# A change to a kernel

A Trainium2 kernel in raw Bass. Each change is traced through the code before it is run; then its result is given, and at the end why.

## The inputs

From the reference program:

~~~python
D_MODEL = 1024
BATCH = 1
SEQ = 256
DEPTH = 1
PLE_DIM = 256
CONV_WIDTH = D_MODEL // 2
CONV_HEADS = 8
CONV_K = 3
SGU_WIDTH = D_MODEL // 2
SGU_HEADS = 8
SGU_HEAD_DIM = SGU_WIDTH // SGU_HEADS
CHUNK = 128
MIX_WIDTH = CONV_WIDTH + SGU_WIDTH
IN_PROJ_WIDTH = 3 * CONV_WIDTH + 2 * SGU_WIDTH
N_GROUPS = 4
EXPERTS_PER_GROUP = 8
TOP_K_INNER = 2
D_EXPERT = D_MODEL // 2
EPS = 1e-6
CHUNK_2 = 64
CONV_DIM = D_MODEL // 2
CONV_WIDTH_2 = 31
N_HEADS = 8
HEAD_DIM = 64
ATT_DIM = N_HEADS * HEAD_DIM
QBLOCK = 128
D_FF = ((8 * D_MODEL + 3 * 256 - 1) // (3 * 256)) * 256
IN_COLS = 2 * CONV_DIM + 3 * ATT_DIM + 2 * D_MODEL
_drawn_inputs = setup_inputs
def setup_inputs(seed=0):
    out = dict(first_inputs(seed))
    for name, value in second_inputs(seed + 1).items():
        if name != "x":
            out[name + "_2"] = value
    return out
def setup_inputs(seed=0):
    import zlib
    import numpy as np
    out = dict(_drawn_inputs(seed))
    spreads = {}
    factors = {'b_group': 2.791,
     'b_router': 3.754,
     'g_ple': 6.17,
     'conv_ln_b_2': 5.093,
     'b_conv_branch_2': 2.992}
    for name, (base, spread) in spreads.items():
        noise = np.random.default_rng([zlib.crc32(name.encode()), seed]).standard_normal(out[name].shape)
        drawn = base * np.exp(spread * noise) if base else spread * noise
        out[name] = __import__('jax').numpy.asarray(drawn.astype(out[name].dtype))
    for name, factor in factors.items():
        out[name] = (out[name] * factor).astype(out[name].dtype)
    return out
~~~

## The kernel

This version passes the check below. Parts that the changes do not touch are left out, as marked.

~~~python
from contextlib import ExitStack
import numpy as np
import concourse.bass as bass
from concourse import mybir
F32 = mybir.dt.float32
R32 = mybir.dt.float32r
I32 = mybir.dt.int32
ALU = mybir.AluOpType
ACT = mybir.ActivationFunctionType
AX = mybir.AxisListType.X
M, ADD, SUB, MAX = ALU.mult, ALU.add, ALU.subtract, ALU.max
T = 256
D = 1024
NE = 32
CAP = 64
NP = NE // 2
# ... lines 17 to 47 left out
        self.earlier = None
# ... lines 49 to 51 left out
        later.earlier = self
        return later
    def at(self, *key):
        return self.sem, self.n[key if len(key) != 1 else key[0]]
    def up(self, *key):
        key = key if len(key) != 1 else key[0]
        assert self.earlier is None or self.earlier.done == len(self.earlier.keys), (key, self.earlier.keys)
        assert self.done < len(self.keys) and self.keys[self.done] == key, (key, self.keys[self.done:self.done + 1])
        self.done += 1
        return self.sem, 1
# ... lines 62 to 64 left out
    def up(self):
        self.n += 1
        return self.sem, 1
    def at(self):
        return self.sem, self.n
def build(nc, dr, out_ap):
    ctx = ExitStack()
    with ctx:
        def sem(name):
            return ctx.enter_context(nc.semaphore(name))
        def sig(name, keys):
            return Sig(sem(name), keys)
# ... lines 77 to 82 left out
        ones = ctx.enter_context(nc.sbuf_tensor("ones", [128, 3, 128], F32))
        flag = ctx.enter_context(nc.sbuf_tensor("flag", [128, 1], I32))
        gsq = ctx.enter_context(nc.sbuf_tensor("gsq", [128, 8], F32))
# ... lines 86 to 90 left out
        ps = [ctx.enter_context(nc.psum_tensor(f"ps{i}", [128, 512], F32)) for i in range(8)]
# ... lines 92 to 111 left out
        one, inv1024, inv512 = ones[:, 0, :], ones[:, 1, :], ones[:, 2, :]
# ... lines 113 to 131 left out
        WH = nc.alloc_sbuf_tensor_at("wh", [128, 8, 1024], R32, offset=ring_at + 16 * SLOT)
        WL = nc.alloc_sbuf_tensor_at("wl", [128, 8, 1024], R32, offset=ring_at + 24 * SLOT)
        pieces = [(key, j) for key in order if key[0] not in ("g", "u", "d") for j in range(2 if key == ("fdn", 5) else 4)]
        n_piece = {k: i for i, k in enumerate(pieces)}
        FIRST = n_piece[("pgate", 0), 0]
        P = ([("in1", 0, j) for j in range(4)] + [("in1", 1, i) for i in range(2)]
# ... lines 138 to 147 left out
        proj = sig("proj", P)
# ... lines 149 to 157 left out
        hi = sig("hi", range(len(pieces)))
        lo = sig("lo", range(len(pieces)))
# ... lines 160 to 172 left out
        def wh(i):
            return piece_view(WH[:, i % 8, :], pieces[i][0][0])
        def wl(i):
            return piece_view(WL[:, i % 8, :], pieces[i][0][0])
# ... lines 177 to 180 left out
        def last_in(k):
            return order[max(x for x in range(N1) if place[x][0] == k)]
# ... lines 183 to 185 left out
        def emptied(name, n):
            if name in ("g", "u"):
                return [gu.at(n // 2, name)]
            if name == "d":
                return [dn.at(n // 2, 1)]
            return [lo.at(max(i for i, (key, _) in enumerate(pieces) if key == (name, n)))]
        split_to = {"act": 0, "dve": 0}
        def split_hi(e, n):
            for i in range(split_to["act"], min(n, len(pieces))):
                (name, m), j = pieces[i]
                if i == 1:
                    e.wait_ge(l_second, 16)
                elif i == 2:
                    e.wait_ge(s_half, 16)
                elif (name, m) == ("pgate", 0):
                    e.wait_ge(*quarter("pgate", j))
                elif j == 0:
                    e.wait_ge(*loaded(name, m))
                if FIRST <= i < FIRST + 8 and i % 4 == 0:
                    for k in ((4, 6) if i % 8 < 4 else (5, 7)):
                        e.wait_ge(*emptied(*last_in(k))[0])
                elif i >= 8:
                    e.wait_ge(*freed_by(i - 8))
                e.activation(wh(i), raw_piece(i), ACT.Copy).then_inc(*hi.up(i))
            split_to["act"] = max(split_to["act"], min(n, len(pieces)))
        def split_lo(e, n):
            for i in range(split_to["dve"], min(n, len(pieces))):
                e.wait_ge(*hi.at(i))
                e.tensor_tensor(wl(i), raw_piece(i), wh(i), SUB).then_inc(*lo.up(i))
            split_to["dve"] = max(split_to["dve"], min(n, len(pieces)))
        def mm(e, o, l, r, first, final):
            return e.matmul(o, l, r, start=first, stop=final, skip_group_check=True)
        def three(e, out, name, n, j, xh, xl, ready=None, cn=8, sub=None, between=None):
            i = n_piece[(name, n), j]
            s = slice(sub * 128, sub * 128 + 128) if sub is not None else slice(0, 128)
            e.wait_ge(*hi.at(i))
            for c in range(cn):
                if ready is not None:
                    e.wait_ge(*ready.at(c))
                mm(e, out, wh(i)[:, c, s], xh[:, c, :], c == 0, False)
                mm(e, out, wh(i)[:, c, s], xl[:, c, :], False, False)
            if between is not None:
                between()
            e.wait_ge(*lo.at(i))
            for c in range(cn):
                k = mm(e, out, wl(i)[:, c, s], xh[:, c, :], False, c == cn - 1)
            k.then_inc(*proj.up(name, n, j if sub is None else 2 * j + sub))
        def four(e, outs, name, n, xh, xl, ready, first=None, at=None, rounded_rows=None):
            i0 = n_piece[(name, n), 0]
            for j in range(4):
                e.wait_ge(*hi.at(i0 + j))
                if first is None:
                    e.wait_ge(*lo.at(i0 + j))
            if first is not None:
                for c in range(8):
                    e.wait_ge(*first.at(c))
                    for j in range(4):
                        mm(e, outs[j], wh(i0 + j)[:, c, :], xh[:, c, :], c == 0, False)
                for j in range(4):
                    e.wait_ge(*lo.at(i0 + j))
                    for c in range(8):
                        mm(e, outs[j], wl(i0 + j)[:, c, :], xh[:, c, :], False, False)
                if at is not None:
                    at(e, 8)
            for c in range(8):
                if rounded_rows is not None:
                    for d in ([0, 1] if c == 0 else [c + 1] if c < 7 else []):
                        e.wait_ge(*rounded_rows.at(d))
                        for j in range(4):
                            mm(e, outs[j], wh(i0 + j)[:, d, :], xh[:, d, :], d == 0, False)
                            mm(e, outs[j], wl(i0 + j)[:, d, :], xh[:, d, :], False, False)
                e.wait_ge(*ready.at(c))
                for j in range(4):
                    if first is None and rounded_rows is None:
                        mm(e, outs[j], wh(i0 + j)[:, c, :], xh[:, c, :], c == 0, False)
                        mm(e, outs[j], wl(i0 + j)[:, c, :], xh[:, c, :], False, False)
                    k = mm(e, outs[j], wh(i0 + j)[:, c, :], xl[:, c, :], False, c == 7)
                    if c == 7:
# ... lines 264 to 269 stand in the diff
            vh, vl = (v[:, i0 % 8:i0 % 8 + 4, :].rearrange("p j (c n) -> p j c n", c=8) for v in (WH, WL))
            e.wait_ge(*hi.at(i0 + 3))
            for h, half in enumerate(halves):
                for c in half:
                    if ready is not None:
                        e.wait_ge(*ready.at(c))
                    mm(e, out, xh[:, c, sl], vh[:, :, c, :], c == halves[0][0], False)
                    mm(e, out, xl[:, c, sl], vh[:, :, c, :], False, False)
                if h == 0:
                    for x in range(4):
                        e.wait_ge(*lo.at(i0 + x))
                for c in half:
                    k = mm(e, out, xh[:, c, sl], vl[:, :, c, :], False, c == halves[-1][-1])
            k.then_inc(*proj.up(name, n, i))
        def mean(e, out, src, w, ready, key):
            n = len(ready)
            for c in range(n):
# ... lines 287 to 293 stand in the diff
            e.activation(dst, src, ACT.Sqrt, bias=eps[:, squared:squared + 1]).then_inc(*roots.up(key))
        def recip(e, key, dst):
            e.wait_ge(*roots.at(key))
            e.reciprocal(dst, dst).then_inc(*recips.up(key))
        vc, ac = Chain(sem("dve_steps")), Chain(sem("act_steps"))
# ... lines 299 to 301 left out
        l_quarter = {"g": ((l_xT, 48), (l_vec, 48), (l_xk, 64)), "u": ((l_cst, 48), (l_wr, 48), (l_pT, 48)),
                     "d": ((l_lb, 48), (l_bb, 160), (l_ws, 80)), "pgate": ((s_half, 32), (l_second, 32), (l_xT2, 32))}
# ... lines 304 to 325 left out
        made = sig("made", ["eps", "ones", "zpad", "gsq", "gpre"])
# ... lines 327 to 351 left out
        def x1_hi(e, n):
            for i in range(2):
                e.wait_ge(*x1.at(n, i))
                e.activation(X1H[:, i, n * 512:n * 512 + 512], XK[:, i, n * 512:n * 512 + 512],
                             ACT.Copy).then_inc(*x1_h.up(n, i))
# ... lines 357 to 366 left out
        def mixer_pe(e):
            def squares(cs):
                for c in cs:
                    e.wait_ge(*(sq0_p if c % 2 else sq0_v if c < 4 else sq0_a).at(c))
                    k = mm(e, ps[2][:, 0:256], inv1024, SQ0[:, c, :], c == 1, c == 6)
                    if c == 6:
                        k.then_inc(*means.up("r1"))
# ... lines 374 to 380 left out
            for j in range(4):
# ... lines 382 to 384 left out
                elif j == 2:
                    e.wait_ge(*roots.at("r1"))
# ... lines 387 to 437 left out
        def mixer_dve(e):
# ... lines 439 to 461 left out
            e.wait_ge(*recips.at("r1"))
            e.tensor_tensor(R2B, R1B, R1B, M).then_inc(*vc.up())
            for j in range(4):
                e.wait_ge(*proj.at("in1", 0, j))
# ... lines 466 to 472 left out
            for i in range(2):
                e.tensor_scalar(VG[:, i, :], VG[:, i, :], VM[:, i:i + 1], None, ADD).then_inc(*xc.up(i))
            split_lo(e, 14)
            for j in range(4):
                e.wait_ge(*proj.at("in1", 2, j))
# ... lines 478 to 486 left out
            for j in range(4):
                z = Z[:, j, 2:258]
                e.wait_ge(*proj.at("in1", 3, j))
# ... lines 490 to 493 left out
                for k in (1, 0):
                    e.wait_ge(*vc.at())
                    e.scalar_tensor_tensor(out=CR[:, j, :], in0=Z[:, j, k:k + 256], scalar=vcol("w_conv", 4 * k + j),
                                           in1=CR[:, j, :], op0=M, op1=ADD).then_inc(*vc.up())
# ... lines 498 to 501 left out
            def gated(j):
                e.wait_ge(*proj.at("in1", 4, j))
# ... lines 504 to 513 left out
            for j in range(4):
                mj = Z[:, j, 2:258]
                mx = mj.rearrange("p (i t) -> p i t", i=2)
                e.wait_ge(*sgu.at(j))
                e.wait_ge(*conv.at(j))
                e.scalar_tensor_tensor(out=mx[:, 0, :], in0=ps[3 + j][:, 0:128], scalar=vcol("g_sgu", j),
                                       in1=BB[:, j, :], op0=M, op1=ADD).then_inc(*vc.up())
                e.scalar_tensor_tensor(out=mx[:, 1, :], in0=ps[3 + j][:, 128:256], scalar=vcol("g_sgu", j),
                                       in1=BB[:, j, :], op0=M, op1=ADD).then_inc(*vc.up())
# ... lines 523 to 535 left out
        def out1_dve(e):
            g = vec[:, VEC["g_final"]:VEC["g_final"] + 8]
            e.tensor_tensor(gsq[:], g, g, M).then_inc(*vc.up())
            e.wait_ge(*vc.at())
            e.tensor_scalar(gsq[:], gsq[:], EPS, 1.0 / 1024, ADD, M).then_inc(*made.up("gsq"))
# ... lines 541 to 544 left out
            def part(n, i):
                x = XK[:, i, n * 512:n * 512 + 512]
                e.wait_ge(*proj.at("out1", n, i))
                e.tensor_tensor(x, x, ps[CB[2 * n + i]][:, :], ADD).then_inc(*x1.up(n, i))
# ... lines 549 to 560 left out
            e.tensor_tensor(R2, R2P[:, 0, :], R2P[:, 1, :], ADD).then_inc(*r2sum.up(0))
# ... lines 562 to 564 left out
        def mixer_act(e):
            e.preload_act_table_set("sqrt_and_others")
            e.wait_ge(l_vec, 16)
            for c in range(8):
                if c % 4 == 0:
                    e.wait_ge(l_xT2 if c else l_xT, 16)
                e.activation(XGH[:, c, :], XT[:, c, :], ACT.Copy, scale=vcol("g_mix", c)).then_inc(*xg_h.up(c))
# ... lines 572 to 575 left out
            e.wait_ge(*means.at("r1"))
# ... lines 577 to 591 left out
            for i in range(2):
                e.wait_ge(*proj.at("in1", 1, i))
# ... lines 594 to 604 left out
            for c in (0, 1, 4, 5, 6, 7, 2, 3):
                if c < 4:
                    e.wait_ge(*bgate.at(c))
                    e.activation(MIXH[:, c, :], CR[:, c, :], ACT.Copy).then_inc(*mix_h.up(c))
                else:
                    e.wait_ge(*mixed.at(c - 4))
                    e.activation(MIXH[:, c, :], Z[:, c - 4, 2:258], ACT.Copy).then_inc(*mix_h.up(c))
                split_hi(e, {0: 25, 1: 26, 2: 27}.get(c, 0))
        def out1_act(e):
            def copied(q):
                e.wait_ge(*turned.at(q))
                e.activation(XT[:, 2 * q:2 * q + 2, :].rearrange("p a b -> p (a b)"), ps[3 + q][:, :],
                             ACT.Copy).then_inc(*xT1_a.up(q))
# ... lines 618 to 640 left out
        at = [50]
# ... lines 642 to 646 left out
        def two(n):
# ... lines 648 to 697 left out
        def route_act(e):
# ... lines 699 to 704 left out
            for h in range(4):
# ... lines 706 to 709 left out
                e.activation(PP[:, 2 * h:2 * h + 2, :].rearrange("p a b -> p (a b)"), ps[PB[h]][:, :],
                             ACT.Copy).then_inc(*pp.up(h))
        def route_dve(e):
            def first_max(src, n, mx, eq, mn):
                i8 = ix8[:, 0:n].unsqueeze(1).to_broadcast([128, 2, n])
                e.tensor_reduce(mx, src, AX, ALU.max).then_inc(*vc.up())
                e.wait_ge(*vc.at())
                e.tensor_tensor(eq, src, mx.unsqueeze(2).to_broadcast([128, 2, n]), ALU.is_equal).then_inc(*vc.up())
# ... lines 718 to 722 left out
                e.tensor_tensor(eq, i8, mn.unsqueeze(2).to_broadcast([128, 2, n]), ALU.is_equal).then_inc(*vc.up())
# ... lines 724 to 726 left out
            for i in range(2):
                e.scalar_tensor_tensor(out=LG[:, i, :], in0=ps[3 + i][:, 0:36], scalar=R2[:, i:i + 1], in1=LB, op0=M,
                                       op1=ADD).then_inc(*logit.up(i))
# ... lines 730 to 738 left out
            for i in range(2):
                e.tensor_reduce(es[:, i, :], em[:, i].rearrange("p g e -> p e g"), AX, ADD).then_inc(*vc.up())
# ... lines 741 to 743 left out
            e.scalar_tensor_tensor(out=e2, in0=oh1, scalar=-1e30, in1=es, op0=M, op1=ADD).then_inc(*vc.up())
# ... lines 745 to 748 left out
            e.tensor_tensor(inb, oh1, oh2, ADD).then_inc(*vc.up())
# ... lines 750 to 757 left out
            e.scalar_tensor_tensor(out=pos, in0=ps[3][:, 0:64].rearrange("p (i e) -> p i e", i=2), scalar=1.0, in1=mk,
                                   op0=ADD, op1=M).then_inc(*vc.up())
            e.wait_ge(*vc.at())
            e.tensor_scalar(pos, pos, -1.0, None, ADD).then_inc(*slots.up(0))
# ... lines 762 to 764 left out
        def combine_dve(e):
            e.wait_ge(*egap.at(0))
            e.tensor_scalar(den, ex, 1.0, None, ADD).then_inc(*vc.up())
# ... lines 768 to 778 left out
            for i in range(2):
                e.scalar_tensor_tensor(out=inn[:, i, :], in0=oh2[:, i, :], scalar=w2[:, i:i + 1], in1=inn[:, i, :],
                                       op0=M, op1=ADD).then_inc(*vc.up())
# ... lines 782 to 979 left out
        def moe_dve(e):
# ... lines 981 to 989 left out
            def gathered(g):
                if g:
                    e.wait_ge(*gu.at(2 * g - 1, "u"))
                for k in range(4):
                    gain = vec[:, VEC["g_ffn"] + 2 * k:VEC["g_ffn"] + 2 * k + 2].unsqueeze(2).to_broadcast([128, 2, 256])
# ... lines 995 to 1019 left out
            def add(q, n):
                for z in (2 * n, 2 * n + 1):
# ... lines 1022 to 1025 left out
                    e.tensor_tensor(x, x, ps[zb(q, z)][:, :], ADD).then_inc(*acc.up(q, z))
# ... lines 1027 to 1033 left out
            for q in range(NP):
                if q == 1:
                    v = many(e)
                elif q == ASK:
# ... lines 1038 to 1042 left out
                if q + 1 < NP:
                    weighed(q + 1)
                if q % 2 == 0 and q + 2 < NP:
                    pick(q // 2 + 1)
                if q % 2 and q + 1 < NP:
                    gathered((q + 1) // 2)
                rest(q, 0)
                if q < NP - 1:
# ... lines 1051 to 1055 left out
            add(NP - 1, 1)
        def moe_act(e):
            for q in range(NP):
                if q == 1:
                    v = many(e)
                elif q == ASK:
                    over(e, v, over_act)
                e.wait_ge(*gu.at(q, "g"))
                e.wait_ge(*rw.at(q))
                if q:
                    e.wait_ge(*ctr.at(q - 1))
                e.activation(HD, ps[0][:, :], ACT.Silu, scale=RW[:, q % 2, 0:1]).then_inc(*silu.up(q))
                e.wait_ge(*ctr.at(q))
# ... lines 1069 to 1076 stand in the diff
                        e.wait_ge(*scat.at(q, 1))
                    elif q and not n:
                        e.wait_ge(*scat.at(q - 1, 3))
                    e.activation(parted(q, n)[0][:, :], ps[5 + n][:, :], ACT.Copy).then_inc(*yh.up(q, n))
        OV = [slot("d", 2 * ASK - 2 + r) for r in range(2)]
# ... lines 1082 to 1104 left out
        def over_pe(e):
# ... lines 1106 to 1118 left out
            for x in range(NE):
                if x:
                    e.wait_ge(*ov_h.at(x - 1, 3, 1))
                mm(e, ps[1][:, 0:256], ident[0:32, x:x + 1].to_broadcast([32, 128]), COT[0:32, :], True,
# ... lines 1123 to 1132 left out
                for j in range(8):
# ... lines 1134 to 1136 left out
                    elif x:
# ... lines 1138 to 1141 left out
        def over_dve(e):
            e.wait_ge(*dn.at(ASK - 1, 1))
            e.tensor_tensor(X1F, X1H[:, :, :], X1L[:, :, :], ADD).then_inc(*ov_in.up("sum"))
# ... lines 1145 to 1156 left out
            for x in range(NE):
# ... lines 1158 to 1166 left out
                for j in range(8):
# ... lines 1168 to 1170 left out
                    e.tensor_tensor(XT[:, j, :], XT[:, j, :], ps[4][:, 0:256], ADD).then_inc(*ov_y.up(x, j))
        def over_act(e):
            for x in range(NE):
                for j in range(4):
                    for z, key in enumerate("gu"):
# ... lines 1176 to 1178 left out
                        elif x:
# ... lines 1180 to 1186 left out
                    elif x:
                        e.wait_ge(*ov_h.at(x - 1, 3, 1))
                    e.activation(OS, ps[2][:, 0:256], ACT.Silu).then_inc(*ov_s.up(x, j))
                for j in range(8):
# ... lines 1191 to 1193 left out
                    elif x:
                        e.wait_ge(*ov_d.at(x - 1, 7))
                    e.dma_start(WD, src).then_inc(ov_l["d"], 16)
        XPH, XPL = rounded("ple_h", o + 2560, 8, 256), rounded("ple_l", o + 4608, 8, 256)
        H5H, H5L = rounded("h5_h", 4096, 8, 256), rounded("h5_l", 6144, 8, 256)
        SQ = A(10240, 8, 256)
        RB = A(o + 512, 4, 256)
        TM = A(o + 1536, 4, 256)
        RC, R45 = A(o, 2), A(o + 256, 256)
        R4 = A(22016, 256)
        ple_h = mix_h.then(range(8))
# ... lines 1205 to 1231 stand in the diff
            for c in range(8):
                if c % 2 == 0:
                    e.wait_ge(*acc.at(NP - 1, c // 2))
                e.activation(XPH[:, c, :], XT[:, c, :], ACT.Copy, scale=vcol("g_ple", c)).then_inc(*ple_h.up(c))
            for c in range(8):
                e.activation(SQ[:, c, :], XT[:, c, :], ACT.Square).then_inc(*sq3.up(c))
            split_hi(e, FIRST + 5)
            def parts(j):
# ... lines 1240 to 1242 left out
                e.activation(H5H[:, j, :], XT[:, j, :], ACT.Copy, scale=gpre[:, j:j + 1]).then_inc(*h5_h.up(j))
                e.wait_ge(*sq3.at(j))
                e.activation(SQ[:, j, :], XT[:, j, :], ACT.Square).then_inc(*sq4.up(j))
            def sigmoid(j):
                e.wait_ge(*scaled.at(j))
                e.activation(TM[:, j % 4, :], TM[:, j % 4, :], ACT.Sigmoid).then_inc(*gate.up(j))
            for j in range(8):
                if j == 1:
                    e.wait_ge(*means.at("r3"))
                    root(e, "r3", RB[:, 0, :], ps[7][:, 0:256])
                    e.preload_act_table_set("sigmoid_and_others")
                split_hi(e, FIRST + 8 + min(j, 4))
# ... lines 1255 to 1261 left out
            parts(7)
            split_hi(e, FIRST + 16)
        def ple_dve(e):
            split_lo(e, FIRST + 4)
            for c in range(8):
# ... lines 1267 to 1273 stand in the diff
                    e.wait_ge(*x3.at(j - 4))
                e.tensor_tensor(TM[:, j % 4, :], ps[j][:, 0:256], RB[:, 0, :], M).then_inc(*scaled.up(j))
            def add(j):
                e.wait_ge(*gate.at(j))
                e.wait_ge(*pp.at(j // 2))
                e.tensor_tensor(TM[:, j % 4, :], TM[:, j % 4, :], PP[:, j, :], M).then_inc(*gated.up(j))
                e.wait_ge(*gated.at(j))
                e.tensor_tensor(XT[:, j, :], XT[:, j, :], TM[:, j % 4, :], ADD).then_inc(*x3.up(j))
            def parts(j):
                e.wait_ge(*x3.at(j))
                e.wait_ge(*h5_h.at(j))
# ... lines 1285 to 1292 stand in the diff
                if j >= 2:
# ... lines 1294 to 1307 stand in the diff
        CA = A(8192, 4, 256)
        QT = A(8192 + 1024, 4, 256)
        KT = A(o + 2560, 4, 256)
        VT = A(o + 3584, 2, 512)
        AB = [A(at, 384) for at in (o + 4608, o + 4992, 11384, 11768)]
        ATH, ATL = rounded("at_h", o + 5376, 4, 256), rounded("at_l", o + 6400, 4, 256)
        assert 11384 + 768 <= o
        GS = KT
        TP = A(19712, 4, 256)
# ... lines 1317 to 1322 stand in the diff
        cpad = sig("cpad", [0])
        glu = sig("glu", range(4))
        q_ = sig("q", range(4))
        k_ = sig("k", range(4))
        rcol = sig("rcol", ["turned"])
# ... lines 1328 to 1345 left out
        at_l = h5.then(range(4))
# ... lines 1347 to 1350 left out
        def taps_dve(e, n):
            for j, k in todo["dve"][:n]:
                src = CU[:, j, k:k + 256]
                if k == 0:
                    e.tensor_scalar(CA[:, j, :], src, dw(j, k), vcol("dw_b", j), M, ADD).then_inc(*tap_v.up(j, k))
                else:
                    e.wait_ge(*tap_v.at(j, k - 1))
                    e.scalar_tensor_tensor(out=CA[:, j, :], in0=src, scalar=dw(j, k), in1=CA[:, j, :], op0=M,
                                           op1=ADD).then_inc(*tap_v.up(j, k))
            del todo["dve"][:n]
        def taps_act(e, n):
            for k in todo["act"][:n]:
                if k is not None:
                    if k > 4:
                        e.wait_ge(*tap_p.at(k - 4))
                    e.activation(TP[:, k % 4, :], CU[:, 3, k:k + 256], ACT.Copy, scale=dw(3, k)).then_inc(*tap_a.up(k))
            del todo["act"][:n]
        def scores(e, h):
# ... lines 1369 to 1373 left out
            elif h == 2:
                e.wait_ge(*rc.at(0))
            elif h >= 4:
# ... lines 1377 to 1407 left out
        def softplus_dve(e, h):
            e.wait_ge(*s_ln.at(h))
            e.scalar_tensor_tensor(out=AB[h % 4], in0=ps[2 + h % 4][:, 0:384], scalar=0.0, in1=AB[h % 4], op0=MAX,
                                   op1=ADD).then_inc(*s_sp.up(h))
        def weights_act(e, h):
            e.wait_ge(*s_suf.at(h))
            e.activation(AB[h % 4], ps[2 + h % 4][:, 0:384], ACT.Exp).then_inc(*s_at.up(h))
        def in2_pe(e):
            def norms(e, c):
# ... lines 1417 to 1432 stand in the diff
                three(e, ps[4 + j][:, 0:256], "in2", 3, j, H5H, H5L)
                if j in (1, 2):
                    scores(e, j - 1)
            for i in range(2):
                k = e.transpose(ps[4][:, i * 128:i * 128 + 128], R45[:, i * 128:i * 128 + 128], ident)
            k.then_inc(*rcol.up("turned"))
            suffix(e, 0)
            wide(e, ps[0][:, :], "in2", 4, 0, H5H, H5L)
            suffix(e, 1)
            scores(e, 2)
            wide(e, ps[1][:, :], "in2", 4, 1, H5H, H5L)
            scores(e, 3)
# ... lines 1445 to 1454 stand in the diff
                e.wait_ge(*gs_in.at(j))
                e.activation(GS[:, j, :], GS[:, j, :], ACT.Sigmoid).then_inc(*gs_sig.up(j))
# ... lines 1457 to 1463 stand in the diff
                    e.wait_ge(*tap_v.at(3, 0))
                taps_act(e, 1)
                if j == 6:
                    softplus_act(e, 0)
            softplus_act(e, 1)
            split_hi(e, IN2 + 23)
            weights_act(e, 0)
            split_hi(e, IN2 + 24)
            taps_act(e, 3)
            e.wait_ge(*rc.at(0))
            for i in range(2):
                e.wait_ge(*proj.at("in2", 4, i))
                e.activation(VT[:, i, :], ps[i][:, :], ACT.Copy, scale=RC[:, i:i + 1]).then_inc(*vv.up(i))
# ... lines 1477 to 1480 left out
            softplus_act(e, 3)
        def in2_dve(e):
            recip(e, "r45", R45)
            e.wait_ge(*recips.at("r45"))
# ... lines 1485 to 1490 stand in the diff
                e.tensor_tensor(GS[:, j, :], GS[:, j, :], R45, M).then_inc(*gs_.up(j))
            e.memset(CU[:, :, 0:30], 0.0).then_inc(*cpad.up(0))
            for j in range(4):
                e.wait_ge(*proj.at("in2", 1, j))
                e.wait_ge(*gs_.at(j))
                e.tensor_tensor(CU[:, j, 30:286], ps[4 + j][:, 0:256], GS[:, j, :], M).then_inc(*glu.up(j))
                split_lo(e, IN2 + 4 + j + 7)
            e.wait_ge(*glu.at(3))
            e.wait_ge(*cpad.at(0))
            e.tensor_scalar(CA[:, 3, :], CU[:, 3, 0:256], dw(3, 0), vcol("dw_b", 3), M, ADD).then_inc(*tap_v.up(3, 0))
            for j in range(4):
                e.wait_ge(*proj.at("in2", 2, j))
                e.scalar_tensor_tensor(out=QT[:, j, :], in0=ps[j][:, 0:256], scalar=0.125, in1=R45, op0=M,
                                       op1=M).then_inc(*q_.up(j))
                split_lo(e, IN2 + 8 + j + 7)
                taps_dve(e, 3)
            for j in range(4):
                if j == 3:
                    softplus_dve(e, 0)
                e.wait_ge(*proj.at("in2", 3, j))
                e.tensor_tensor(KT[:, j, :], ps[4 + j][:, 0:256], R45, M).then_inc(*k_.up(j))
                split_lo(e, IN2 + 12 + j + 7)
# ... lines 1513 to 1519 left out
            split_lo(e, IN2 + 24)
# ... lines 1521 to 1523 left out
        def att_pe(e):
            for g in range(16):
                n, j = chunks[g]
                e.wait_ge(*(vv.at(g) if g < 2 else sg_in.at(g - 2)))
                three(e, ps[j % 2][:, 0:256], "in2", 5 + n, j, H5H, H5L)
# ... lines 1529 to 1534 left out
        def att_dve(e):
            def gate(g):
                n, j = chunks[g]
                dst, jj = (SGC if n < 2 else SGA), 4 * (n % 2) + j
                e.wait_ge(*proj.at("in2", 5 + n, j))
# ... lines 1540 to 1543 left out
            for g in range(16):
                if g:
                    gate(g - 1)
                split_lo(e, IN2 + 20 + g + 7)
# ... lines 1548 to 1556 left out
        def att_act(e):
            def rounded_part(j):
                e.wait_ge(*s_val.at(2 * j + 1))
                e.activation(ATH[:, j, :], ps[6 + j % 2][:, 0:256], ACT.Copy).then_inc(*at_h.up(j))
            for g in range(16):
# ... lines 1562 to 1567 left out
                split_hi(e, IN2 + 20 + g + 7)
                taps_act(e, 1)
            taps_act(e, 1000)
        def att_pool(e):
            for k in range(1, 31):
                e.wait_ge(*tap_a.at(k))
                e.wait_ge(*(tap_p.at(k - 1) if k > 1 else tap_v.at(3, 0)))
                e.tensor_tensor(CA[:, 3, :], CA[:, 3, :], TP[:, k % 4, :], ADD).then_inc(*tap_p.up(k))
# ... lines 1576 to 1578 left out
        MGH, MGL = rounded("mg_h", 8192, 8, 256), rounded("mg_l", 10240, 8, 256)
        AB0, CB0 = n_piece[("ab", 0), 0], n_piece[("cb", 0), 0]
        ca_c = sig("ca_c", range(4))
        ca_sq = sq4.then(range(4))
# ... lines 1583 to 1593 left out
        def merge_pe(e):
# ... lines 1595 to 1600 left out
            mean(e, ps[0][:, 0:256], CA, inv512, [tap_v.at(j, 30) for j in range(3)] + [tap_p.at(30)], "mu")
# ... lines 1602 to 1604 left out
            mean(e, ps[1][:, 0:256], TMP, inv512, [ca_sq.at(x) for x in range(4)], "var")
            for j in range(1, 8):
                branch(j)
            for j in range(8):
                if CBW[j] is not None:
                    e.wait_ge(*ma.at(CBW[j]))
# ... lines 1611 to 1616 stand in the diff
                e.activation(TMP[:, x, :], CA[:, x, :], ACT.Square).then_inc(*ca_sq.up(x))
            split_hi(e, AB0 + 8)
            e.wait_ge(*means.at("var"))
            root(e, "rs", RS, ps[1][:, 0:256])
            for n, v in ((1, SGA), (0, SGC)):
# ... lines 1622 to 1629 left out
            for x in range(4):
                e.wait_ge(*ca_s.at(x))
                e.activation(CAH[:, x, :], CA[:, x, :], ACT.Copy).then_inc(*ca_h.up(x))
            e.preload_act_table_set("sqrt_and_others")
            split_hi(e, OUT2 + 4)
            for j in range(8):
# ... lines 1636 to 1638 left out
                e.activation(MGH[:, j, :], SGC[:, j, :], ACT.Copy).then_inc(*mg_h.up(j))
        def merge_dve(e):
            e.wait_ge(*means.at("mu"))
# ... lines 1642 to 1646 left out
            split_lo(e, AB0 + 8)
# ... lines 1648 to 1653 left out
            for j in range(8):
                e.wait_ge(*proj.at("ab", 0, j))
# ... lines 1656 to 1660 left out
            split_lo(e, OUT2 + 4)
            e.wait_ge(*sg.at(0))
            for j in range(8):
                e.wait_ge(*proj.at("cb", 0, j))
                e.scalar_tensor_tensor(out=SGC[:, j, :], in0=ps[CBK[j]][:, 0:256], scalar=vcol("b_cb", j),
                                       in1=SGC[:, j, :], op0=ADD, op1=M).then_inc(*mc.up(j))
                e.wait_ge(*mc.at(j))
                e.wait_ge(*ma.at(j))
                e.tensor_tensor(SGC[:, j, :], SGC[:, j, :], SGA[:, j, :], ADD).then_inc(*mg.up(j))
                if j:
                    e.wait_ge(*mg_h.at(j - 1))
                    e.tensor_tensor(MGL[:, j - 1, :], SGC[:, j - 1, :], MGH[:, j - 1, :], SUB).then_inc(*mg_l.up(j - 1))
            e.wait_ge(*mg_h.at(7))
            e.tensor_tensor(MGL[:, 7, :], SGC[:, 7, :], MGH[:, 7, :], SUB).then_inc(*mg_l.up(7))
# ... lines 1675 to 1679 left out
        OUT2 = n_piece[("out2", 0), 0]
        MB = (0, 1, 5, 6, 7, 2, 3, 0)
        sq6 = ca_sq.then(range(8))
        sum6 = sig("sum6", ["four", "six", "pair", "all"])
        sum7 = sig("sum7", ["eps", "four", "two", "one", "all"])
        mx = sig("mx", range(8))
# ... lines 1686 to 1689 left out
        up = mg_l.then(range(8))
        sq7 = sq6.then(range(8))
        def out2_pe(e):
            e.wait_ge(*mc.at(3))
            four(e, [ps[MB[j]][:, 0:256] for j in range(4)], "out2", 0, MGH, MGL, mg_l)
            for j in range(4, 8):
                e.wait_ge(*(mx.at(0) if j == 7 else mc.at(j + 1)))
                three(e, ps[MB[j]][:, 0:256], "out2", 1, j - 4, MGH, MGL)
            e.wait_ge(*sum6.at("all"))
# ... lines 1699 to 1704 stand in the diff
                n, j = jj // 4, jj % 4
                e.wait_ge(*proj.at("out2", n, j))
                if jj == 0:
                    e.wait_ge(*mg_l.at(7))
                e.activation(SQM[:, jj, :], ps[MB[jj]][:, 0:256], ACT.Square).then_inc(*sq6.up(jj))
                e.activation(MX[:, jj, :], ps[MB[jj]][:, 0:256], ACT.Copy, scale=vcol("post2", jj)).then_inc(*mx.up(jj))
                split_hi(e, OUT2 + (8, 8, 8, 12, 12, 13, 14, 14)[jj])
            e.wait_ge(*means.at("r6"))
            root(e, "r6", R6, ps[4][:, 0:256])
            for j in range(8):
                e.wait_ge(*x5.at(j))
                e.activation(XUH[:, j, :], XT[:, j, :], ACT.Copy, scale=vcol("fpre2", j)).then_inc(*up_h.up(j))
                e.activation(SQM[:, j, :], XT[:, j, :], ACT.Square).then_inc(*sq7.up(j))
            split_hi(e, OUT2 + 16)
        def out2_dve(e):
            split_lo(e, OUT2 + 6)
            recip(e, "r4", R4)
            e.wait_ge(*recips.at("r4"))
            for c in range(8):
                if c == 4:
                    split_lo(e, OUT2 + 8)
                e.scalar_tensor_tensor(out=XT[:, c, :], in0=XT[:, c, :], scalar=vcol("g_final", c), in1=R4, op0=M,
                                       op1=M).then_inc(*x4.up(c))
# ... lines 1728 to 1734 stand in the diff
            e.wait_ge(*sum6.at("six"))
            e.tensor_tensor(SQM[:, 0, :], SQM[:, 0, :], SQM[:, 1, :], ADD).then_inc(*sum6.up("pair"))
            e.wait_ge(*sq6.at(6))
            e.wait_ge(*sum6.at("pair"))
            e.tensor_tensor(SQM[:, 0, :], SQM[:, 0, :], SQM[:, 6, :], ADD).then_inc(*sum6.up("all"))
            split_lo(e, OUT2 + 14)
            e.wait_ge(*roots.at("r6"))
            for j in range(9):
                if j < 8:
# ... lines 1744 to 1746 left out
                    e.wait_ge(*mx.at(j))
                    e.tensor_tensor(XT[:, j, :], XT[:, j, :], MX[:, j, :], ADD).then_inc(*x5.up(j))
# ... lines 1749 to 1754 left out
            e.tensor_tensor(SQM[:, 0:4, :], SQM[:, 0:4, :], SQM[:, 4:8, :], ADD).then_inc(*sum7.up("four"))
            e.wait_ge(*sum7.at("four"))
            e.tensor_tensor(SQM[:, 0:2, :], SQM[:, 0:2, :], SQM[:, 2:4, :], ADD).then_inc(*sum7.up("two"))
            e.wait_ge(*sum7.at("two"))
            e.tensor_tensor(SQM[:, 0, :], SQM[:, 0, :], SQM[:, 1, :], ADD).then_inc(*sum7.up("one"))
            e.wait_ge(*sum7.at("one"))
            e.tensor_tensor(SQM[:, 0, :], SQM[:, 0, :], ES, ADD).then_inc(*sum7.up("all"))
            split_lo(e, OUT2 + 16)
# ... lines 1763 to 1778 left out
        bank = {u: n % 7 for n, u in enumerate(uses)}
        before = {u: uses[n - 7] if n >= 7 else None for n, u in enumerate(uses)}
# ... lines 1781 to 1791 left out
        def emptied_bank(e, use):
# ... lines 1793 to 1795 left out
            elif bank[use] == 4:
                e.wait_ge(*roots.at("r6"))
            else:
                e.wait_ge(*mx.at(max(j for j in range(8) if MB[j] == bank[use])))
        def up_pe(e):
            for use in uses[:4]:
                emptied_bank(e, use)
            four(e, [ps[bank[use]][:, 0:256] for use in uses[:4]], "fup", 0, XUH, XUL, up, rounded_rows=up_h)
            for jj in range(2, 22):
                s, j = jj // 2, jj % 2
                for z, key in enumerate("gu"):
                    emptied_bank(e, (key, jj))
                    three(e, ps[bank[key, jj]][:, 0:256], "fup", s, 2 * j + z, XUH, XUL)
                    if (key, jj) == ("g", 2):
                        e.wait_ge(*sum7.at("all"))
                        mm(e, ps[7][:, 0:256], inv1024, SQM[:, 0, :], True, True).then_inc(*means.up("r7"))
                if jj == 7:
                    e.wait_ge(*roots.at("r7"))
# ... lines 1814 to 1824 left out
        def up_act(e):
            e.dma_start(GB, dr["gpost"].partition_broadcast(128)).then_inc(l_gb, 16)
            for jj in range(22):
                s, j = jj // 2, jj % 2
                g = TG[:, jj % 2, :]
                if jj == 0:
                    e.wait_ge(*means.at("r7"))
# ... lines 1832 to 1835 left out
                e.activation(FFH[:, jj, :], TG[:, 2 + jj % 2, :], ACT.Copy).then_inc(*ff_h.up(jj))
                split_hi(e, n_piece[("fup", s), 2 * j + 1] + 7)
                if jj == 9:
                    for i in range(2):
                        for q in range(2):
                            e.wait_ge(*x5t.at(i, q))
                            e.wait_ge(*recips.at("r6"))
                            e.activation(X5[:, i, q * 512:q * 512 + 512], ps[bank["x", i, q]][:, :], ACT.Copy,
                                         scale=SM2[:, 6 + i:7 + i]).then_inc(*x5k.up(i, q))
        def up_dve(e):
            for jj in range(22):
                s, j = jj // 2, jj % 2
                g, u = TG[:, jj % 2, :], TG[:, 2 + jj % 2, :]
                if jj == 0:
                    recip(e, "r7", R7)
                    e.wait_ge(*recips.at("r7"))
                e.wait_ge(*proj.at("fup", s, 2 * j))
# ... lines 1853 to 1855 left out
                e.wait_ge(*proj.at("fup", s, 2 * j + 1))
# ... lines 1857 to 1865 left out
                if jj == 7:
# ... lines 1867 to 1869 left out
                    e.reciprocal(SM2[:, 6:8], SM2[:, 6:8]).then_inc(*recips.up("r6"))
        def down_pe(e):
            def part(k, x):
# ... lines 1873 to 1875 left out
                if x == 0 or k >= 16:
                    e.wait_ge(*hi.at(i))
# ... lines 1878 to 1882 left out
                e.wait_ge(*lo.at(i))
# ... lines 1884 to 1886 left out
                z.then_inc(*proj.up(name, k, x))
# ... lines 1888 to 1896 left out
            for h in range(2):
                b = ps[2 + h][:, :]
                for k in range(16, 22):
# ... lines 1900 to 1905 left out
                    if h:
                        z.then_inc(*proj.up("fdn", k, 1))
                    elif k == 21:
                        z.then_inc(*proj.up("fdn", "half"))
        def down_act(e):
# ... lines 1911 to 1913 left out
            e.wait_ge(*proj.at("fup", 10, 3))
            for i in range(2):
                for n in range(2):
                    e.wait_ge(*(proj.at("fdn", "half") if (i, n) == (1, 0) else proj.at("fdn", 21, i)))
# ... lines 1918 to 1926 left out
        def down_dve(e):
# ... lines 1928 to 1930 left out
            for i in range(2):
                rr = SM2[:, 4 + i:5 + i]
                for n in range(2):
                    sl = slice(n * 512, n * 512 + 512)
                    e.wait_ge(*o_sq.at(i, n))
                    if n:
                        e.tensor_tensor(rr, SM2[:, 2 * i:2 * i + 1], SM2[:, 2 * i + 1:2 * i + 2], ADD).then_inc(*o_sum.up(i))
# ... lines 1938 to 1940 left out
                for n in range(2):
                    sl = slice(n * 512, n * 512 + 512)
                    e.wait_ge(*o_n.at(i, n))
                    e.scalar_tensor_tensor(out=OUT[:, i, sl], in0=OUT[:, i, sl], scalar=rr, in1=X5[:, i, sl], op0=M,
                                           op1=ADD).then_inc(*o_.up(i, n))
        src_of = {"in1": "w_in", "out1": "w_out", "pgate": "w_pg", "in2": "w_in2", "cb": "w_cb",
                  "ab": "w_ab", "out2": "w_out2", "fup": "w_up2", "fdn": "w_dn2"}
        def loads(e):
# ... lines 1949 to 1951 left out
            for i, (name, n) in enumerate(order):
# ... lines 1953 to 1960 left out
                if (name, n) in (("d", 3), ("g", 5)):
                    key = "g" if name == "d" else "u"
                    steps = [x for z, x in part.keys if z == key] + [7]
# ... lines 1964 to 1971 left out
                if fill > 1:
                    old = order[max(x for x in range(i) if place[x][0] == k)]
                    for was in emptied(*old):
                        e.wait_ge(*was)
                    if old in (("d", 2 * ASK - 2), ("d", 2 * ASK - 1)):
                        e.wait_ge(*asked.at(0))
                elif 4 <= k < 8:
                    e.wait_ge(*proj.at("out1", 1 if k in (4, 6) else 0, 1))
                elif k == 9:
                    e.wait_ge(*mix.at(3))
                    e.wait_ge(*proj.at("in1", 4, 3))
# ... lines 1983 to 2132 left out
~~~

## The check

Each version is built for the chip and then run in the instruction-level simulator with its race detector on. The run must end, and the outputs must be finite and agree with the reference within bounds. A version can fail by a data race, a semaphore race, a deadlock, NaN or inf, wrong values, a read of memory that it has not written, or a refusal by the build. The simulator fills memory that was never written with NaN and refuses most reads of bytes that still belong to an earlier tile. The race detector takes semaphore waits and drains, with what follows from them, as order. Queue order serves between TensorE's matmuls and transposes, except in the row-tile case below; on another engine it does not order a compute instruction's write after an earlier compute instruction's read, whatever the distance. It also counts as data races, when nothing orders them, two engines on one PSUM bank and 32-partition quadrant, reads included; two matmuls from different row tiles of one tiling mode into one bank and quadrant; and two Pool instructions in which different Q7 cores both read or both write the same 16 partitions, the cores being counted from each operand's start partition. A wait on an engine's compute instruction covers its earlier compute instructions. Most reads of SBUF or PSUM bytes last written under another tensor's name are refused, padding included.

## Change 1, to the kernel above

~~~diff
--- before.py
+++ after.py
@@ -264,6 +264,21 @@
                         k.then_inc(*proj.up(name, n, j))
                 if first is None and at is not None:
                     at(e, c)
+        def four_late(e, outs, name, n, xh, xl, ready, at):
+            i0 = n_piece[(name, n), 0]
+            for j in range(4):
+                e.wait_ge(*hi.at(i0 + j))
+            for c in range(8):
+                e.wait_ge(*ready.at(c))
+                for j in range(4):
+                    mm(e, outs[j], wh(i0 + j)[:, c, :], xh[:, c, :], c == 0, False)
+                    mm(e, outs[j], wh(i0 + j)[:, c, :], xl[:, c, :], False, False)
+                at(e, c)
+            for j in range(4):
+                e.wait_ge(*lo.at(i0 + j))
+                for c in range(8):
+                    k = mm(e, outs[j], wl(i0 + j)[:, c, :], xh[:, c, :], False, c == 7)
+                k.then_inc(*proj.up(name, n, j))
         def wide(e, out, name, n, i, xh, xl, ready=None, halves=(range(8),)):
             i0 = n_piece[(name, n), 0]
             sl = slice(i * 128, i * 128 + 128)
@@ -287,7 +302,7 @@
                 e.wait_ge(*ready[c])
                 k = mm(e, out, w, src[:, c, :], c == 0, c == n - 1)
             k.then_inc(*means.up(key))
-        means = sig("means", ["r1", "r3", "r4", "r5", "mu", "var", "r6", "r7"])
+        means = sig("means", ["r1", "r3", "r5", "r4", "mu", "var", "r6", "r7"])
         roots = sig("roots", ["r1", "rt", "vv", "r2", "r3", "r45", "r4", "rs", "r6", "r7", "o0", "o1"])
         recips = sig("recips", ["r1", "rt", "vv", "r2", "r3", "r45", "rs", "r4", "r7", "r6", "o0", "o1"])
         def root(e, key, dst, src, squared=0):
@@ -1069,8 +1084,6 @@
                 if q:
                     e.wait_ge(*dn.at(q - 1, 1))
                 e.activation(HT.rearrange("p a b -> p (a b)"), ps[4][:, :], ACT.Copy).then_inc(*b4.up(q))
-                if q == NP - 1:
-                    split_hi(e, FIRST + 1)
                 for n in range(2):
                     e.wait_ge(*dn.at(q, n))
                     if n and q < NP - 1:
@@ -1205,27 +1218,36 @@
         ple = mix.then(range(8))
         sq3 = vsq.then(range(8))
         scaled = sig("scaled", range(8))
+        sum3 = sig("sum3", ["four", "two", "all"])
+        sum4 = sig("sum4", ["four", "two", "all"])
+        SUM4 = RB[:, 1, :]
         gate = sig("gate", range(8))
         gated = sig("gated", range(8))
         x3 = sig("x3", range(8))
         h5_h = ple_h.then(range(8))
         h5 = ple.then(range(8))
         sq4 = sq3.then(range(8))
-        def sums(e, c):
+        def sum_gained(e, c):
             e.wait_ge(*sq4.at(c))
-            a = mm(e, ps[6][:, 0:256], inv1024, SQ[:, c, :], c == 0, c == 7)
-            b = mm(e, ps[7][:, 0:256], gsq[:, c:c + 1].to_broadcast([128, 128]), SQ[:, c, :], c == 0, c == 7)
+            k = mm(e, ps[7][:, 0:256], gsq[:, c:c + 1].to_broadcast([128, 128]), SQ[:, c, :], c == 0, c == 7)
             if c == 7:
-                a.then_inc(*means.up("r4"))
-                b.then_inc(*means.up("r5"))
+                k.then_inc(*means.up("r5"))
+        def added(e, out, ready, steps):
+            e.wait_ge(*ready.at(7))
+            e.tensor_tensor(SQ[:, 0:4, :], SQ[:, 0:4, :], SQ[:, 4:8, :], ADD).then_inc(*steps.up("four"))
+            e.wait_ge(*steps.at("four"))
+            e.tensor_tensor(SQ[:, 0:2, :], SQ[:, 0:2, :], SQ[:, 2:4, :], ADD).then_inc(*steps.up("two"))
+            e.wait_ge(*steps.at("two"))
+            e.tensor_tensor(out, SQ[:, 0, :], SQ[:, 1, :], ADD).then_inc(*steps.up("all"))
         def ple_pe(e):
-            def norm3(e, c):
-                mean(e, ps[7][:, 0:256], SQ, inv1024, [sq3.at(x) for x in range(8)], "r3")
-            four(e, [ps[j][:, 0:256] for j in range(4)], "pgate", 0, XPH, XPL, ple, first=ple_h, at=norm3)
+            four(e, [ps[j][:, 0:256] for j in range(4)], "pgate", 0, XPH, XPL, ple, first=ple_h)
             for j in range(4, 8):
                 if j == 7:
                     e.wait_ge(*recips.at("r3"))
                 three(e, ps[j][:, 0:256], "pgate", 1, j - 4, XPH, XPL)
+                if j == 4:
+                    e.wait_ge(*sum3.at("all"))
+                    mm(e, ps[7][:, 0:256], inv1024, SQ[:, 0, :], True, True).then_inc(*means.up("r3"))
         def ple_act(e):
             split_hi(e, FIRST + 4)
         def ple_act_rows(e):
@@ -1267,7 +1289,8 @@
                 e.wait_ge(*ple_h.at(c))
                 e.scalar_tensor_tensor(out=XPL[:, c, :], in0=XT[:, c, :], scalar=vcol("g_ple", c), in1=XPH[:, c, :],
                                        op0=M, op1=SUB).then_inc(*ple.up(c))
-            split_lo(e, FIRST + 8)
+            added(e, SQ[:, 0, :], sq3, sum3)
+            split_lo(e, FIRST + 6)
             def scale(j):
                 e.wait_ge(*proj.at("pgate", j // 4, j % 4))
                 if j >= 4:
@@ -1285,8 +1308,9 @@
                 e.scalar_tensor_tensor(out=H5L[:, j, :], in0=XT[:, j, :], scalar=gpre[:, j:j + 1], in1=H5H[:, j, :],
                                        op0=M, op1=SUB).then_inc(*h5.up(j))
             for j in range(8):
-                if j == 1:
+                if j == 0:
                     recip(e, "r3", RB[:, 0, :])
+                    split_lo(e, FIRST + 8)
                     e.wait_ge(*recips.at("r3"))
                 if j >= 1:
                     scale(j - 1)
@@ -1294,14 +1318,13 @@
                     add(j - 2)
                 if j >= 3:
                     parts(j - 3)
-                split_lo(e, FIRST + (8, 8, 9, 10, 12, 12, 12, 12)[j])
             scale(7)
             add(6)
             parts(5)
             add(7)
             parts(6)
             parts(7)
-            split_lo(e, FIRST + 16)
+            split_lo(e, FIRST + 13)
         SGC = A(2048, 8, 256)
         SGA = A(o + 512, 8, 256)
         CU = A(10240, 4, 286)
@@ -1317,6 +1340,7 @@
         IDR, NMR = rounded("id_r", 20736, 128), rounded("nm_r", 20864, 128)
         IN2 = n_piece[("in2", 0), 0]
         gs_in = sig("gs_in", range(4))
+        r4m = sig("r4m", [0])
         gs_sig = sig("gs_sig", range(4))
         gs_ = sig("gs", range(4))
         x4 = sig("x4", range(8))
@@ -1417,16 +1441,18 @@
                 if c == 5:
                     e.wait_ge(*scaled.at(7))
                     for x in range(5):
-                        sums(e, x)
-                elif c == 6:
-                    for x in range(5, 8):
-                        sums(e, x)
-            four(e, [ps[j][:, 0:256] for j in range(4)], "in2", 0, H5H, H5L, h5, at=norms)
+                        sum_gained(e, x)
+                if c >= 5:
+                    sum_gained(e, c)
+            four_late(e, [ps[j][:, 0:256] for j in range(4)], "in2", 0, H5H, H5L, h5, norms)
             for j in range(4):
-                e.wait_ge(*(scaled.at(4 + j) if j < 2 else roots.at("r4" if j == 2 else "r45")))
+                e.wait_ge(*(scaled.at(4 + j) if j < 3 else roots.at("r45")))
                 three(e, ps[4 + j][:, 0:256], "in2", 1, j, H5H, H5L)
+            e.wait_ge(*gs_in.at(3))
+            e.wait_ge(*sum4.at("all"))
+            mm(e, ps[3][:, 0:256], inv1024, SUM4, True, True).then_inc(*means.up("r4"))
             for j in range(4):
-                e.wait_ge(*gs_in.at(j))
+                e.wait_ge(*(gs_in.at(j) if j < 3 else r4m.at(0)))
                 three(e, ps[j][:, 0:256], "in2", 2, j, H5H, H5L)
             for j in range(4):
                 e.wait_ge(*glu.at(j))
@@ -1445,10 +1471,6 @@
         def in2_act(e):
             e.wait_ge(*means.at("r5"))
             root(e, "r45", R45, ps[7][:, 0:256], squared=1)
-            for was in emptied(*last_in(8)):
-                e.wait_ge(*was)
-            e.wait_ge(*means.at("r4"))
-            root(e, "r4", R4, ps[6][:, 0:256])
             e.preload_act_table_set("sigmoid_and_others")
             split_hi(e, IN2 + 12)
             for j in range(4):
@@ -1457,7 +1479,12 @@
             e.preload_act_table_set("natural_log_exp_and_others")
             split_hi(e, IN2 + 14)
             for x, (dst, at) in enumerate(((IDR[:, :], C_ID), (NMR[:, :], C_NM))):
+                if x == 0:
+                    for was in emptied(*last_in(8)):
+                        e.wait_ge(*was)
                 e.activation(dst, cst[:, at:at + 128], ACT.Copy).then_inc(*masks.up(x))
+            e.wait_ge(*means.at("r4"))
+            e.activation(R4, ps[3][:, 0:256], ACT.Copy).then_inc(*r4m.up(0))
             for j in range(8):
                 split_hi(e, IN2 + 15 + j)
                 if j == 0:
@@ -1485,6 +1512,8 @@
             for j in range(4):
                 e.wait_ge(*proj.at("in2", 0, j))
                 e.tensor_tensor(GS[:, j, :], ps[j][:, 0:256], R45, M).then_inc(*gs_in.up(j))
+            split_lo(e, IN2 + 8)
+            added(e, SUM4, sq4, sum4)
             split_lo(e, IN2 + 10)
             for j in range(4):
                 e.wait_ge(*gs_sig.at(j))
@@ -1611,6 +1640,7 @@
                 three(e, ps[CBK[j]][:, 0:256], "cb", 0, j // 2, CAH, CAL, ca_l if j == 0 else None, cn=4, sub=j % 2)
         def merge_act(e):
             e.preload_act_table_set("sqrt_and_others")
+            root(e, "r4", R4, R4)
             e.wait_ge(*proj.at("in2", 8, 3))
             for x in range(4):
                 e.wait_ge(*ca_c.at(x))
@@ -1699,6 +1729,9 @@
             mm(e, ps[4][:, 0:256], inv1024, SQM[:, 0, :], True, False)
             e.wait_ge(*sq6.at(7))
             mm(e, ps[4][:, 0:256], inv1024, SQM[:, 7, :], False, True).then_inc(*means.up("r6"))
+            e.wait_ge(*mx.at(4))
+            for x in range(12):
+                mm(e, ps[7][:, 0:256], MGH[:, 0, 0:128], MGH[:, 0, :], x == 0, x == 11)
         def out2_act(e):
             split_hi(e, OUT2 + 8)
             for jj in range(8):
@@ -1728,7 +1761,6 @@
             split_lo(e, OUT2 + 12)
             e.wait_ge(*sq6.at(3))
             e.tensor_tensor(SQM[:, 0:2, :], SQM[:, 0:2, :], SQM[:, 2:4, :], ADD).then_inc(*sum6.up("four"))
-            split_lo(e, OUT2 + 13)
             e.wait_ge(*sq6.at(5))
             e.wait_ge(*sum6.at("four"))
             e.tensor_tensor(SQM[:, 0:2, :], SQM[:, 0:2, :], SQM[:, 4:6, :], ADD).then_inc(*sum6.up("six"))
~~~

### Trace

1. Hunks in order.
   - `four_late` is added: the wh/xh and wh/xl passes by c, then the wl/xh pass per j.
   - `means` keys are reordered: r5 before r4.
   - `moe_act` loses `split_hi(e, FIRST + 1)` at the last q.
   - `sums` becomes `sum_gained` (ps[7]). `added` on the Vector engine folds SQ, with new signals sum3 and sum4 and `SUM4 = RB[:, 1, :]`.
   - `ple_pe` drops `norm3`; one matmul into ps[7] after j == 4 gives r3.
   - `ple_dve`: `added(... sum3)`, with the split_lo points moved.
   - `in2_pe`: `four_late`, and r4 as one matmul into ps[3]. `in2_act` copies ps[3] to R4; `merge_act` takes the root later.
   - `out2_pe`: twelve extra matmuls into ps[7]. `out2_dve` loses `split_lo(e, OUT2 + 13)`.

2. Signal order. `Sig.up` asserts that increments are emitted in key order per signal. For `means`, the tensor queue emits r3, then r5 (inside `four_late`), then r4, then mu, var, r6: this matches the new list. `roots` is "r1, rt, vv, r2, r3, r45, r4, rs". The Scalar engine emits r45 in `in2_act` and r4 at the head of `merge_act`, before `root(e, "rs", ...)`. `recips` has r45, rs, r4; `recip(e, "r4", R4)` in `out2_dve` is unchanged. All three agree.

3. `root` prints only its activation here; its head is in the unprinted stretch around the hunk, where lines 287 to 293 end with `def root(e, key, dst, src, squared=0):` followed directly by the activation. So `root` itself holds no wait on `means`. The old code waited `means.at("r4")` before it. In `merge_act`, `root(e, "r4", R4, R4)` reads R4, which the Scalar engine wrote by `e.activation(R4, ps[3][:, 0:256], ACT.Copy).then_inc(*r4m.up(0))`. Is this read-after-write ordered by a semaphore on the Scalar engine? No `r4m` wait stands there. Between the two the Scalar engine waits on `proj.at("in2", 4, i)`, which the tensor queue posts after `e.wait_ge(*(gs_in.at(j) if j < 3 else r4m.at(0)))` for in2,2,3. So the copy completes, the tensor queue passes the r4m wait, its later matmuls post proj in2,4, and the Scalar engine waits on that. The order follows through the tensor queue.

4. r3 path. Scalar squares each c with sq3; Vector runs `added(e, SQ[:, 0, :], sq3, sum3)`, waiting `sq3.at(7)`, which covers earlier ones. "four" reads SQ 0..7 and writes 0..3. "two" waits for it. "all" writes SQ[:,0,:] in place, aligned elementwise. The tensor matmul waits sum3 "all" after three(j=4). The bank is ps[7], which pgate j=7 takes after `recips.at("r3")`, hence after the root read ps[7]. Was ps[7] free before? The old kernel began r3 in ps[7] at norm3, earlier. Fine.

5. Deadlock around r3. pgate 1,0 needs lo of FIRST+4; Vector does `split_lo(e, FIRST + 6)` after `added`, reaching FIRST+5. lo(FIRST+4) needs hi(FIRST+4): the Scalar engine issues `split_hi(e, FIRST + 5)` after the squares, before the loop. lo(FIRST+5) needs hi(FIRST+5), issued at j = 0 by `split_hi(e, FIRST + 8 + min(j, 4))`, which at j=0 reaches FIRST+7. These writes reuse slots mod 8: FIRST..FIRST+7 fill the eight slots on the emptied waits, so hi does not depend on pgate there. At j=1 the Scalar engine waits means r3, which needs three(j=4) and sum3; both are reachable. What Scalar does in the rest of j = 0 is in left-out lines 1255 to 1261 (parts or sigmoid with offsets, judging by `parts(7)` after the loop).

6. Vector at j == 0: `recip(e, "r3", ...)` waits roots r3, from Scalar j=1. Previously recip stood at j=1, and j=0 held `split_lo(e, FIRST + 8)`. `split_lo(e, FIRST + 8)` now follows the recip. Tensor three(j=5) needs lo(FIRST+5), which is within split_lo(FIRST+6). j=6 needs lo(FIRST+6), after the recip; the recip needs means r3, issued after j=4. No cycle. Scalar at j=1 then runs split_hi(FIRST+9), i.e. piece FIRST+8, on `freed_by(FIRST)`: proj of pgate 0,0, from `four` with no need of later lo. At j=2..4 pieces FIRST+9..11 wait pgate 0,1..3. Good. After the loop `split_hi(e, FIRST + 16)` frees on pgate 1: fine.

7. Later split_lo. The loop's split_lo calls are gone; `split_lo(e, FIRST + 13)` after parts(7). Now `four_late` needs lo only at the end, while hi of IN2+0..3 (IN2 = FIRST+8) is needed first. Vector does not run lo until parts(7), whose wait needs x3, gates and h5_h, not in2. split_lo(FIRST+13) covers pieces to FIRST+12 = IN2+4; hi FIRST+12 waits pgate 1,0, done. Next, in2,1 needs lo IN2+4..7. Vector runs `recip(e, "r45", R45)`, waits, then GS j over `proj.at("in2", 0, j)`, then `split_lo(e, IN2 + 8)`. Left-out 1485 shows no extra split. In2,1,0 (piece IN2+4) is done; j=1 needs lo(IN2+5) after GS 0..3, which need in2,0 and r45. r45 comes from means r5, in `four_late`'s `at` at c = 7. No cycle: in2,0 precedes in2,1 on the tensor queue.

8. `raw_piece` slots and `loads`: `emptied` uses the max lo of a raw slot, so delayed lo delays loads. Could a load needed earlier wait on a lo that comes later? hi at `split_hi(e, IN2 + 12)` needs raw of in2 1 and 2 (IN2+4..11); on the Scalar engine it precedes nothing that Vector needs before lo IN2+7 except gs_sig. Fine. Vector then does `added(e, SUM4, sq4, sum4)`, then split_lo(IN2+10).

9. sum_gained: at c=5, x=0..4, then c=5, 6, 7 each once. ps[7] is start at c=0, stop at c=7. `scaled.at(7)` frees ps[7]. In `four_late` `at(e, c)` interleaves with banks 0..3 only. Scaled(7) on Vector: `scale(7)` precedes parts(5), which gives h5(5); the tensor queue at c=5 waits h5(5) first, fine. sq4 on Scalar comes from `parts(j)`, not in2. SQ overwritten: parts' Square waits `sq3.at(j)`, but SQ[:,0,:] is read by the r3 matmul and 0..7 by `added`. Scalar's parts(0) waits x3 (by H5H from the new XT; its wait sits in left-out 1240-1242), which follows recip r3, roots r3, means r3. So the matmul and all adds precede. Closed.

10. `added(SUM4)` overwrites SQ[:, 0:4] which the tensor queue reads in sum_gained. Order: Vector has waited `proj.at("in2", 0, 3)`, posted after those matmuls. Good. SUM4 = RB[:,1,:] at o+512+256..o+1024. One other user of those bytes: `SGA = A(o + 512, 8, 256)`, written later; SUM4 is read by the r4 matmul. SGA's writers are in att, gate, after in2,5; ordered by proj. The name must match: RB row 1 is written by Vector as SUM4 before the read. CU = A(10240,..) overlaps SQ: `e.memset(CU[:, :, 0:30])` on Vector follows `added` and the in2,0 waits; the last add's read of SQ rows 0,1 (10240..10752) precedes the memset, which writes CU row 0 at 10240..10270 and row 1 at 10526. Is there a wait on sum4 "all" on Vector? Between lie split_lo(IN2+10) waits and `gs_sig.at(j)`. Queue order does not order a write after an earlier read on this engine. split_lo(IN2+10) covers pieces IN2+8, IN2+9 with `hi` waits, from Scalar, which gives nothing after `added`. gs_sig comes from the Scalar sigmoid waiting gs_in, older than `added`.

11. Question: does anything cover it? The GS muls carry `gs_` increments, but the memset follows them with no wait on gs_: `e.tensor_tensor(GS[:, j, :], GS[:, j, :], R45, M).then_inc(*gs_.up(j))` then `e.memset(CU[:, :, 0:30], 0.0)`. hi(IN2+8), hi(IN2+9) wait freed_by(IN2+0..1): proj in2,0. No tie to sum4. The "two" add reads rows 0..3 but is waited by "all"; "four" reads are covered too. The final add's read of SQ row 0 (10240..10495) and row 1 (10496..10751) against memset bytes 10240..10269 and 10526..10555 stays unordered. Before, SQ's last readers were tensor matmuls before in2,0's proj, which Vector had waited. Lines 1485 to 1490 stand fully in the hunk, so no wait is hidden among them.

12. Remaining places. The r4 matmul into ps[3]: waits gs_in(3), so ps[3] is read out; in2,2,3 waits r4m. The Scalar copy of ps[3] waits means r4, after in2,1. R4 at 22016 keeps the emptied waits, now before IDR. `four_late` wl pass stops at c=7. The extra ps[7] matmuls wait mx(4): MB[4]=6 and MB[3]=7, mx(4) covers mx(3), so ps[7] is read; the next use of ps[7] is r7, tensor queue. MGH is legal R32.

13. Finding. The memset of CU overwrites bytes the last `added` instruction reads on the same engine, with only distance between. The Trainium skill says of the Vector DRAIN that it is a start-to-start gap and not a data-visibility fence, and by the check's rule queue order does not order a write after a read. The forecast is a data race on the SQ/CU bytes, met in every schedule since no wait stands between. The remaining doubt is that both names map to one region through `A`, and 10240 is printed for both.

Verdict before the run: it fails with a data race (chance of passing: 17 in 100).

### Result

The version failed with a data race.

~~~text
PsumBankConflict: PSUM bank conflict (core 0): PE WRITE(ps3) and the earlier DVE READ(ps3) both use PSUM bank 3, partitions 0-31, and nothing orders them: the earlier instruction is DVE instruction #396 and engine PE is only synchronized with DVE instructions through #395.
Prior Instruction I-12735 : DVE TensorTensor wait:S[proj]>=26 out=[dt.float32@arena_set+14592:[[22528, 128], [1, 256]]] in=[dt.float32@ps3_set:[[512, 128], [1, 256]], dt.float32@arena_set+12800:[[22528, 128], [1, 256]]] op=AluOpType.mult  update:S[scaled]++1
Current Instruction I-7099 :  PE Matmult out=[dt.float32@ps3_set:[[512, 128], [1, 256]]] in=[dt.float32r@h5_h_65_set:[[2048, 128], [1, 256]], dt.float32r@wh_50_set+7168:[[8192, 128], [1, 128]]] start_tensor_calc=True stop_tensor_calc=False tile_size=(128, 128) tile_position=(0, 0) 
~~~

## Trying a fix

The message pairs the `scaled` multiply of `scale(3)` (Vector #396, reading ps3) with the opening `H5H` matmul into ps3; PE knows Vector only through #395. In `ple_dve`, `parts(0)` runs at j = 3, `scale(3)` at j = 4. Thus `h5.at(0)` covers `scale(0)` to `scale(2)`, not `scale(3)`. The old `four` first waited for lo pieces made after `scale(3)`; `four_late` postpones those waits, exposing bank 3. PE must wait for `scaled.at(3)` before `four_late`; this keeps the late lo pass. Step 11's separate same-engine hazard needs mending too: the `CU` memset follows the last `SUM4` add's reads of `SQ` unordered, so Vector must wait for `sum4.at("all")`.

~~~diff
--- before.py
+++ after.py
@@ -1445,4 +1445,5 @@
                 if c >= 5:
                     sum_gained(e, c)
+            e.wait_ge(*scaled.at(3))
             four_late(e, [ps[j][:, 0:256] for j in range(4)], "in2", 0, H5H, H5L, h5, norms)
             for j in range(4):
@@ -1519,4 +1520,5 @@
                 e.wait_ge(*gs_sig.at(j))
                 e.tensor_tensor(GS[:, j, :], GS[:, j, :], R45, M).then_inc(*gs_.up(j))
+            e.wait_ge(*sum4.at("all"))
             e.memset(CU[:, :, 0:30], 0.0).then_inc(*cpad.up(0))
             for j in range(4):
~~~

`scaled.at(3)` orders all four bank reads before `four_late`; neither `scale(3)` nor what stands ahead of it on Vector needs `four_late`, so no wait cycle arises. The `sum4` wait names an earlier Vector instruction and closes the `SQ`/`CU` overlap. Neither edit changes a count or space. The main remaining risk is a hidden reuse of `MGH` while the twelve added matmuls read it, or another order formerly supplied by the moved lo waits. Chance of passing: 77 in 100.

The patched version passed the check.

The passing run confirms that the `scaled.at(3)` wait cures the bank fault; the patched version was not run on a chip. The wait precedes all of `four_late`, so it also holds back the first matmuls into banks 0 to 2, whose reads `h5.at(0)` already covered. The wait on `sum4.at("all")` was not tested alone. The `MGH` risk in the forecast is a guess at left-out lines.

## Why change 1 failed

The deciding rule is in the check and the Trainium skill's PSUM page: two engines on one bank and quadrant need order, reads included. Before the change, `split_lo` to FIRST + 12 in trip j = 4 gave it, through the wait on `lo` of FIRST + 11. That page says the hardware does not arbitrate, raises PSUM_COLLISION and mostly gives colliding reads wrong data; the matmul could also overwrite pgate sums not yet read.

The trace in hindsight. The forecast was right, but by a wrong cause: the trace blamed the CU memset, and the reported pair is on bank 3.

Step 7 came nearest, noting that `four_late` "needs lo only at the end", but tested only for deadlock, not what those waits had ordered.

Step 12 is false in one place: "MB[4]=6 and MB[3]=7". MB is (0, 1, 5, 6, 7, 2, 3, 0), so MB[3] = 6 and MB[4] = 7; `mx.at(4)` still frees ps[7].

Steps 10, 11 and 13: the failing run does not report the memset race. The patched version adds a wait for it beside the bank wait, so whether the check would flag it alone is not run.

Step 8 counts in2 1 among the pieces of `split_hi(e, IN2 + 12)`, though `split_hi(e, FIRST + 16)` took them before, and it puts `gs_sig` before lo of IN2+7, though Vector waits for `gs_sig` only after `split_lo(e, IN2 + 8)`; neither changes its conclusion.

Step 5 rested partly on left-out lines, and steps 6, 7, 8 and 11 on the unprinted body of `freed_by`. Step 3 calls the head of `root` unprinted and step 7 calls line 1485 left out; both stand in the diff, and neither slip changes a conclusion. No step checked that banks 0 to 3 had been read before `four_late` started them.

To carry over. When a wait, here the one on `lo`, is dropped or moved later, list the accesses that it ordered besides the result it names, PSUM reads included. Then check that the remaining waits still cover each of them that conflicts with an instruction now free to run earlier.
